# A change to a kernel

A Trainium2 kernel in raw Bass. Each change is traced through the code before it is run; then its result is given, and at the end why.

## The inputs

From the reference program:

~~~python
D_MODEL = 2048
BATCH = 1
SEQ = 256
DEPTH = 1
N_MIXERS = 3
EPS = 1e-6
SB_HEADS = 16
SB_HEAD_DIM = D_MODEL // SB_HEADS
SB_WIDTH = SB_HEADS * SB_HEAD_DIM
Q_BLOCK = 128
GM_CHUNK = 128
GM_GROUPS = 16
GM_WIDTH = D_MODEL
GM_GROUP_DIM = GM_WIDTH // GM_GROUPS
SSD_INNER = 2 * D_MODEL
SSD_HEAD_DIM = 64
SSD_HEADS = SSD_INNER // SSD_HEAD_DIM
SSD_GROUPS = 8
SSD_HPG = SSD_HEADS // SSD_GROUPS
SSD_STATE = 128
SSD_CONV = 4
SSD_CHUNK = 128
SSD_CONV_DIM = SSD_INNER + 2 * SSD_GROUPS * SSD_STATE
SSD_PROJ = SSD_INNER + SSD_CONV_DIM + SSD_HEADS
MLP_HIDDEN = 4 * D_MODEL
N_A = len(range(0, DEPTH, N_MIXERS))
N_B = len(range(1, DEPTH, N_MIXERS))
N_C = len(range(2, DEPTH, N_MIXERS))
DEPTH_2 = 2
MIX = D_MODEL
D_MLA = MIX // 2
D_CONV = MIX - D_MLA
N_HEADS = 8
NOPE_DIM = 128
ROPE_DIM = 64
V_DIM = D_MLA // N_HEADS
QK_DIM = NOPE_DIM + ROPE_DIM
Q_LORA = 512
KV_LORA = 256
ROPE_THETA = 10000.0
CONV_K = 31
_drawn_inputs = setup_inputs
def setup_inputs(seed=0):
    out = dict(first_inputs(seed))
    for name, value in second_inputs(seed + 1).items():
        if name != "x":
            out[name + "_2"] = value
    return out
def setup_inputs(seed=0):
    import zlib
    import numpy as np
    out = dict(_drawn_inputs(seed))
    spreads = {}
    factors = {'norm_mix_g': 3.837,
     'norm_mlp_g': 3.291,
     'sb_q_norm_g': 8.0,
     'sb_k_norm_g': 8.0,
     'ada_b_2': 4.893,
     'norm_g_2': 3.779,
     'q_lat_g_2': 8.0,
     'kv_lat_g_2': 8.0,
     'q_norm_g_2': 8.0,
     'k_norm_g_2': 8.0,
     'glu_b_2': 8.0,
     'dw_b_2': 8.0,
     'conv_ln_g_2': 5.456,
     'conv_ln_b_2': 8.0,
     'b_pw_2': 8.0}
    for name, (base, spread) in spreads.items():
        noise = np.random.default_rng([zlib.crc32(name.encode()), seed]).standard_normal(out[name].shape)
        drawn = base * np.exp(spread * noise) if base else spread * noise
        out[name] = __import__('jax').numpy.asarray(drawn.astype(out[name].dtype))
    for name, factor in factors.items():
        out[name] = (out[name] * factor).astype(out[name].dtype)
    return out
~~~

## The kernel

This version passes the check below. Parts that the changes do not touch are left out, as marked.

~~~python
import numpy as np
import concourse.bass as bass
from concourse import mybir
from collections import defaultdict
from contextlib import ExitStack
F32 = mybir.dt.float32
F32R = mybir.dt.float32r
I32 = mybir.dt.int32
ALU = mybir.AluOpType
ACT = mybir.ActivationFunctionType
AXX = mybir.AxisListType.X
K = 1024
EPS = 1e-6
D = 2048
NR, NH, LA = 5, 4, 3
# ... lines 16 to 18 left out
    def up(self, *name):
        self.n += self.step
        self.value[name] = self.n
        return self.sem, self.step
    def at(self, *name):
        return self.sem, self.value.get(name, 1)
class Banks:
    def __init__(self, P, first, ready, emptied):
        self.P, self.first, self.sem_ready, self.sem_emptied = P, first, ready, emptied
# ... lines 28 to 32 left out
    def ap(self, name):
        return self.P[:, self.first + self.use.get(name, 0) % 4, :]
    def filled(self, name):
        return self.sem_ready[self.use.get(name, 0) % 4], 1
    def ready(self, name):
        n = self.use.get(name, 0)
        return self.sem_ready[n % 4], n // 4 + 1
    def drained(self, name):
        return self.sem_emptied[self.use.get(name, 0) % 4], 1
    def emptied(self, name):
        n = self.use.get(name, 0)
        return self.sem_emptied[n % 4], n // 4 + 1
class Nothing:
    def wait_ge(self, *a, **k):
        return self
# ... lines 48 to 51 left out
        self.g, self.c, self.src, self.r0, self.k0, self.nk, self.c0, self.w = g, c, src, r0, k0, nk, c0, w
        self.first, self.last, self.pair, self.n = first, last, pair, n
        self.halves = g[0] == "z" and c < 4
def build(nc, A, out):
    ctx = ExitStack()
    with ctx:
        sem = lambda n: ctx.enter_context(nc.semaphore(n))
        at = [16640]
        def put(name, shape, dt=F32, off=None, align=32):
            size = int(np.prod(shape[1:])) * 4
            if off is None:
                off = at[0] = (at[0] + align - 1) // align * align
                at[0] += size
            return nc.alloc_sbuf_tensor_at(name, shape, dt, offset=off)
        RAW = put("RAW", [128, NR, 1024])
        WH = put("WH", [128, NH, 1024], F32R)
# ... lines 68 to 75 stand in the diff
        BL = put("BL", [128, 16, 256], F32R)
        oFB = at[0]
        FB = put("FB", [128, 4, 512])
        ACH = put("ACH", [128, 1024], F32R, off=oFB + 4 * K)
        oPB = at[0]
# ... lines 81 to 87 left out
        MOD = put("MOD", [128, 2, 48])
# ... lines 89 to 97 left out
        SCL = put("SCL", [128, 16], off=oCC)
        ST = put("ST", [128, 80])
        GQ = put("GQ", [128, 4])
        oS = (at[0] + 255) // 256 * 256
# ... lines 102 to 113 left out
        SQ = put("SQ", [128, 1024], off=oS + 8 * K)
        V1 = put("V1", [128, 2, 512], off=oS + 12 * K)
        QT1 = put("QT1", [128, 2, 4, 256], off=oS + 16 * K)
        TL = put("TL", [128, 4, 384], off=oS + 24 * K)
        TA = put("TA", [128, 4, 384], off=oS + 30 * K)
        TN = put("TN", [128, 4, 384], off=oS + 36 * K)
        TNH = put("TNH", [128, 4, 384], F32R, off=oS + 24 * K)
        TNL = put("TNL", [128, 4, 384], F32R, off=oS + 36 * K)
# ... lines 122 to 128 stand in the diff
        AG = put("AG", [128, 8, 64], off=oS + 35 * K)
        UT = put("UT", [128, 8, 286], off=oS)
        SQL = put("SQL", [128, 4, 512], off=oS)
        SMG = put("SMG", [128, 2, 1024], off=o2)
        SCG = put("SCG", [128, 2, 1024], off=o2 + 8 * K)
# ... lines 134 to 157 left out
        P = ctx.enter_context(nc.psum_tensor("P", [128, 8, 512], F32))
# ... lines 159 to 161 left out
        rows = [[("norm_mlp_g", 16), ("norm_g_2", 32), ("q_lat_g_2", 8), ("kv_lat_g_2", 4),
# ... lines 163 to 179 left out
        units, done, after, pairs_used, side = [], {}, defaultdict(list), [0, 0], [0]
        opened = {}
        def unit(g, c, src, r0, k0, nk, c0, w, first, last, pair=None):
            if first:
                p = side[0] if pair is None else pair
                side[0] = 1 - p
                opened[g, c] = (p, pairs_used[p])
                pairs_used[p] += 1
            done[g, c] = len(units)
            units.append(Unit(g, c, src, r0, k0, nk, c0, w, first, last, opened[g, c][0], opened[g, c][1]))
# ... lines 190 to 205 left out
        for cs in ((0, 1), (2, 3)):
            for lo, hi in ((0, 12), (12, 16)):
                for c in cs:
                    for k in range(lo, hi, 2):
                        unit("wo", c, A["sb_w_o"][0], k * 128, k, 2, 512 * c, 512, k == 0, k == 14)
        for c in range(4):
            d = done["wo", c]
            after[d] += [("x_add", "wo", c), ("x_square", "wo", c)]
            after[d + 2].append(("x_turn", "m1", 2 * c))
# ... lines 215 to 227 stand in the diff
                    unit(("m2", e), c, A["mlp_w_out"][0], e * 1024 + k * 128, k, 2, 512 * c, 512, k == 0, k == 6)
                if e < 7 or c < 3:
                    after[done[("m2", e), c]].append(("x_add", ("m2", e), c))
                if e == 7 and c < 3:
                    after[done[("m2", e), c]].append(("x_square", ("m2", e), c))
# ... lines 233 to 379 left out
        pair_emptied = [sem("pair_emptied0"), sem("pair_emptied1")]
        T = Banks(P, 4, [sem(f"bank_ready{i}") for i in range(4)], [sem(f"bank_emptied{i}") for i in range(4)])
        half_done, half_of = sem("half_done"), {("m2", 7): 1, ("ob", 0): 2, ("ob", 1): 3}
# ... lines 383 to 388 left out
        tally = lambda n: Tally(sem(n))
        first_h, first_l = tally("first_high"), tally("first_low")
        one_r, ada_h, ada_l, ada_row = tally("ones_rounded"), tally("ada_high"), tally("ada_low"), tally("ada_row")
        un_r, tn_high, tn_low = tally("sum_masks_rounded"), tally("sb_neg_high"), tally("sb_neg_low")
        cols, c_act, angle_d, angle_a = tally("columns"), tally("c_act"), tally("angle_vec"), tally("angle_sin")
        sq_sum, ms, rstd = tally("square_sums"), tally("mean_square"), tally("rstd")
# ... lines 395 to 401 stand in the diff
        q_sq, q_ms, q_rstd, q_rot, rot = tally("q_squares"), tally("q_mean"), tally("q_rstd"), tally("q_rotated"), tally("rotating")
        k_sq, k_ms, k_rs, k_nrm, k_rope = tally("k_squares"), tally("k_mean"), tally("k_rstd"), tally("k_scale"), tally("k_rope")
        rope_zero = tally("rope_rows_cleared")
        mx, ex, rcp, o_high = tally("score_max"), tally("score_exp"), tally("score_recip"), tally("o_high")
        conv_d, x_mid, p_bias, p_gated = tally("conv"), tally("x_half_added"), tally("p_biased"), tally("p_gated")
# ... lines 407 to 413 stand in the diff
            p, n = opened[g, c]
            return pair_emptied[p], n + 1
        def psum(g, c, t, w=512):
            return P[:, 2 * opened[g, c][0] + t, 0:w]
        flat = lambda ap: ap.rearrange("p a b -> p (a b)")
        tiles = lambda ap: ap.rearrange("p (a b) -> p a b", b=128)
        low_of = {"qkv": (AH, AL), "wo": (BH, BL), "m1": (AH, AL)}
# ... lines 421 to 431 left out
        def tensor_program(e):
            def bank(name):
                n = T.take(name)
                if n >= 4:
                    e.wait_ge(T.sem_emptied[n % 4], n // 4)
                return T.ap(name)
            def turn(pb, src, i, kt, last=None):
                for t in range(2):
                    m = e.transpose(pb[:, (2 * i + t) * 128:(2 * i + t + 1) * 128], src[:, t, kt * 128:(kt + 1) * 128], IDN)
                return m
            def x_turn(g, i):
                pb = bank(("x_turn", g, i))
                e.wait_ge(*((s_x1, 16) if (g, i) == ("qkv", 1) else x_ready[g, i // 2]))
                turn(pb, X, 0, 2 * i)
                turn(pb, X, 1, 2 * i + 1).then_inc(*T.filled(("x_turn", g, i)))
            def x_first(k):
                pb = bank(("x_first", k))
                e.wait_ge(s_x[0], 16)
                turn(pb, X, 0, k).then_inc(*T.filled(("x_first", k)))
# ... lines 451 to 466 left out
            def ada_sum(l, pc):
# ... lines 468 to 471 left out
                for i in range(2):
                    pb = bank(("ada", l, pc, i))
                    e.matmul(pb, ONR[:, :], ACH[:, i * 512:(i + 1) * 512], start=True, stop=False)
                    e.matmul(pb, ONR[:, :], ACL[:, slot, i * 512:(i + 1) * 512], start=False, stop=True).then_inc(*T.filled(("ada", l, pc, i)))
            def mod_turn(l):
                pb = bank(("mod", l))
                e.wait_ge(s_mods, 16 * (l + 1))
                e.transpose(pb[:, 0:48], MR[0:48, :], CST[0:48, 0:48]).then_inc(*T.filled(("mod", l)))
            def qk_turn(j, kind):
                e.wait_ge(*qk_done.at(j, kind))
                for hp in range(2):
# ... lines 483 to 485 left out
                    m.then_inc(*T.filled(("qk", j, kind, hp)))
            def sb_scores(j, hp):
                for kind in range(2):
                    e.wait_ge(*T.emptied(("qk", j, kind, hp)))
                for h in (2 * hp, 2 * hp + 1):
# ... lines 491 to 493 left out
                    m.then_inc(*T.filled(("z", j, h)))
            def sb_sums(j, hp):
# ... lines 496 to 502 left out
                for h, pb in zip(heads, pbs):
                    e.matmul(pb[:, 128:256], NGR[:, :], TNH[:, h, 256:384], start=False, stop=False, skip_group_check=True)
                    m = e.matmul(pb[:, 128:256], NGR[:, :], TNL[:, h, 256:384], start=False, stop=True, skip_group_check=True)
                    m.then_inc(*T.filled(("sum", j, h)))
            def sb_out(j, hp):
                pb = bank(("av", j, hp))
                e.wait_ge(*emptied("qkv", 3 * j + 2))
                for i in range(2):
                    h = 2 * hp + i
                    e.wait_ge(*a_mask.at(j, h))
                    o = pb[:, i * 256:(i + 1) * 256]
                    v0, v1 = V1[:, 0, h * 128:(h + 1) * 128], V1[:, 1, h * 128:(h + 1) * 128]
                    e.matmul(o[:, 0:128], v0, TA[:, h, 0:128], start=True, stop=True)
# ... lines 516 to 526 stand in the diff
                for k in range(4):
                    m = e.matmul(pb[:, k * 128:(k + 1) * 128], X[:, t, (4 * q + k) * 128:(4 * q + k + 1) * 128], DG[:, t, :], start=True, stop=True)
                m.then_inc(*T.filled(("h", l, t, q)))
            def glu(l, ct):
                pb = bank(("glu", l, ct))
                U = (U0, U1)[ct // 2 % 2]
                e.wait_ge(*emptied(("z", l), ct // 2))
                turn(pb, U, 0, ct % 2)
                turn(pb, U, 1, 2 + ct % 2).then_inc(*T.filled(("glu", l, ct)))
            def lat_turn(l, c, i):
# ... lines 537 to 540 left out
                turn(pb, src, 1, 2 * i + 1).then_inc(*T.filled(("lat", l, c, i)))
            def att_turn(l, g, which):
# ... lines 543 to 553 left out
                m.then_inc(*T.filled(("tt", l, g, which)))
            def att_scores(l, g, h):
# ... lines 556 to 563 left out
                m.then_inc(*T.filled(("sc", l, g, h)))
# ... lines 565 to 570 left out
            def att_out(l, g):
# ... lines 572 to 579 left out
                m.then_inc(*T.filled(("ao", l, g)))
            def att_back(l, g):
# ... lines 582 to 585 left out
                turn(pb, src, 1, 1).then_inc(*T.filled(("ab", l, g)))
            def ln_mean(l):
                pb = bank(("lnm", l))
                for part in range(2):
                    e.wait_ge(*ln_d.at(l, "sum", part))
                for i, x in enumerate((FB[:, 2, 0:256], FB[:, 3, 0:256], FB[:, 3, 256:512])):
                    m = e.matmul(pb[:, 0:256], ONE, x, start=i == 0, stop=i == 2)
                m.then_inc(*T.filled(("lnm", l)))
            def ln_var(l):
# ... lines 595 to 600 left out
                m.then_inc(*T.filled(("lnv", l)))
            def ln_scale(l):
# ... lines 603 to 606 left out
                m.then_inc(*T.filled(("lnr", l)))
            def gate_row(l):
                pb = bank(("gate", l))
                e.wait_ge(*T.emptied(("mod", l)))
                e.transpose(pb[0:16, 0:128], MOD[:, l, 32:48], IDN).then_inc(*T.filled(("gate", l)))
            def p_turn(l, c, i):
                pb = bank(("pt2", l, c, i))
                e.wait_ge(*p_gated.at(l, c))
# ... lines 615 to 632 stand in the diff
                    e.wait_ge(*T.emptied(("lat", g[1], 4 if g[0] == "q" else 5, k // 2)))
                elif g[0] == "p":
                    e.wait_ge(*ul_low.at(g[1], k // 2))
                elif g[0] == "oa":
                    e.wait_ge(*T.emptied(("ab", g[1], k // 2)))
# ... lines 638 to 647 left out
            e.transpose(pb[:, 0:16], VR[0:16, 0, :], CST[0:16, 0:16]).then_inc(*T.filled(("mix", 0)))
# ... lines 649 to 653 left out
            def enter(n):
                u = units[n]
                if u.first and u.n:
                    e.wait_ge(pair_emptied[u.pair], u.n)
                if u.c == 0:
                    await_rows(u.g, u.k0)
                if n:
                    e.wait_ge(w_low, n + 1)
            def rows(n, k, t):
                u, s = units[n], n % NH
                H, L = low_of[u.g]
                if u.g[0] == "z" and u.c == 0:
                    l, kt = u.g[1], u.k0 + k
                    e.wait_ge(*h_low.at(l, t, kt // 4, kt // 2 % 2 if kt < 4 else 0))
                if n == 0 and t == 0:
                    e.wait_ge(*T.emptied(("x_first", k)))
                    e.wait_ge(*((w_low, 1) if k else first_l.at(0)))
                wh, wl = WH[:, s, k * u.w:(k + 1) * u.w], WL[:, s, k * u.w:(k + 1) * u.w]
                o = P[:, 2 * u.pair + t, 0:u.w]
                xh, xl = H[:, u.k0 + k, t * 128:(t + 1) * 128], L[:, u.k0 + k, t * 128:(t + 1) * 128]
# ... lines 674 to 679 stand in the diff
                        tasks[name](*a)
            def two_by_row(n):
                layer = L0.index(n) if n in L0 else None
                enter(n)
                for k in range(2):
                    rows(n, k, 0)
                if layer is not None:
                    h_turn(layer, 1, 0)
# ... lines 688 to 692 left out
                else:
                    h_turn(layer, 1, 1)
                for i in range(2):
                    rows(n + i, 0, 1)
                    rows(n + i, 1, 1).then_inc(unit_done, 1)
                    side_tasks(n + i)
            for n, u in enumerate(units):
                if n in by_row:
# ... lines 701 to 709 stand in the diff
            def wait_chunk(g, c):
                e.wait_ge(unit_done, done[g, c] + 1)
            scratch_free = []
            def square_sum(scratch, x, total, tally, *name, scale=1.0):
                if scratch_free:
                    e.wait_ge(*scratch_free.pop())
                e.activation(scratch, x, ACT.Square, scale=scale, accum_out=total).then_inc(*tally.up(*name))
                scratch_free.append(tally.at(*name))
            def x_turn(g, i):
                gain = VC[:, 0:16] if g == "qkv" else col["norm_mlp_g"]
                e.wait_ge(*(T.emptied(("mix", 0)) if g == "qkv" else cols.at("rest")))
                if g == "m1":
                    e.wait_ge(unit_done, done["qkv", 11] + 1)
                e.wait_ge(*T.ready(("x_turn", g, i)))
# ... lines 724 to 727 left out
            def x_first(k):
# ... lines 729 to 732 left out
                e.activation(AH[:, k, :], pb[:, 0:256], ACT.Copy, scale=VC[:, k:k + 1]).then_inc(*x_high.up("first", k))
            def w_first(k):
                e.wait_ge(*((raw_second, 16) if k else (raw[0], landed[0])))
                h = slice(512 * k, 512 * k + 512)
                e.activation(WH[:, 0, h], RAW[:, 0, h], ACT.Copy).then_inc(*((w_high, 1) if k else first_h.up(0)))
# ... lines 738 to 748 left out
            def x_end_square(g, t):
# ... lines 750 to 762 left out
            def qk_evict(j, kind):
# ... lines 764 to 770 left out
                m.then_inc(pair_emptied[opened["qkv", 3 * j + kind][0]], 1)
            def v_evict(j):
                wait_chunk("qkv", 3 * j + 2)
# ... lines 774 to 777 left out
                m.then_inc(pair_emptied[opened["qkv", 3 * j + 2][0]], 1)
            def qk_turn(j, kind):
                e.wait_ge(*cols.at("gq"))
                sc = GQ[:, 0:1] if kind == 0 else col["sb_k_norm_g"]
                for hp in range(2):
# ... lines 783 to 786 left out
                    e.activation(flat(QT1[:, kind, 2 * hp:2 * hp + 2, :]), T.ap(name), ACT.Copy, scale=sc).then_inc(*T.drained(name))
            def sb_scores(j, hp):
                for h in (2 * hp, 2 * hp + 1):
# ... lines 790 to 792 left out
                    e.activation(TL[:, h, :], T.ap(("z", j, h))[:, 0:384], ACT.Abs).then_inc(*lnexp.up(j, h, "abs"))
                    e.wait_ge(*lnexp.at(j, h, "abs"))
                    e.activation(TL[:, h, :], TL[:, h, :], ACT.Exp, scale=-1.0).then_inc(*lnexp.up(j, h, "exp"))
                    e.wait_ge(*lnexp.at(j, h, "exp"))
                    e.activation(TL[:, h, :], TL[:, h, :], ACT.Ln, bias=1.0).then_inc(*lnexp.up(j, h, "ln"))
            def sb_high(j, hp):
                if j == 0 and hp == 0:
                    e.wait_ge(s_cst, 16)
                    e.activation(UNR[:, :], UN, ACT.Copy)
                    e.activation(NGR[:, :], NG, ACT.Copy).then_inc(*un_r.up(0))
                for h in (2 * hp, 2 * hp + 1):
                    e.wait_ge(*tn_mask.at(j, h))
                    e.activation(TNH[:, h, :], TN[:, h, :], ACT.Copy).then_inc(*tn_high.up(j, h))
            def sb_sums(j, hp):
                for h in (2 * hp, 2 * hp + 1):
                    e.wait_ge(*T.emptied(("sum", j, h)))
                    e.activation(TA[:, h, :], TA[:, h, :], ACT.Exp).then_inc(*a_exp.up(j, h))
            def sb_out(j, hp):
                e.wait_ge(*T.ready(("av", j, hp)))
# ... lines 812 to 835 stand in the diff
            def h_first(l, t, i):
                e.wait_ge(*(T.emptied(("h", l, t, 0)) if i else h_full.at(l, t)))
                h_high_half(l, t, 2 * i, 2, (l, t, 0, i))
            def h_shift(l, t, q):
                name = ("h", l, t, q)
# ... lines 841 to 843 left out
                for j in range(4):
                    kt = 4 * q + j
                    m = e.activation(FB[:, buffer(t, q), j * 128:(j + 1) * 128], T.ap(name)[:, j * 128:(j + 1) * 128], ACT.Identity,
                                     scale=SCL[:, kt:kt + 1], bias=MOD[:, l, kt:kt + 1])
                m.then_inc(*T.drained(name))
            def h_split(l, t, q):
                e.wait_ge(*T.emptied(("h", l, t, q)))
                h_high_half(l, t, 4 * q, 4, (l, t, q, 0))
            def z_evict(l, c):
                g = ("z", l)
                wait_chunk(g, c)
                drained = (pair_emptied[opened[g, c][0]], 1)
                if c < 4:
                    dst = (U0, U1)[c % 2]
                    if c > 1:
                        e.wait_ge(*T.ready(("glu", l, 2 * c - 3)))
                    e.activation(dst[:, 0, :], psum(g, c, 0), ACT.Copy)
                    e.activation(dst[:, 1, :], psum(g, c, 1), ACT.Copy).then_inc(*drained)
                elif c == 4:
                    e.activation(NQ[:, 0, :], psum(g, c, 0), ACT.Copy)
                    e.activation(NQ[:, 1, :], psum(g, c, 1), ACT.Copy).then_inc(*drained)
# ... lines 865 to 867 left out
                elif c == 5:
# ... lines 869 to 871 left out
                    m.then_inc(*drained)
# ... lines 873 to 882 left out
            def glu(l, ct):
# ... lines 884 to 889 left out
            def lat_turn(l, c, i):
# ... lines 891 to 907 left out
            def k_evict(l, g):
                wait_chunk(("k", l), g)
                e.wait_ge(*lat_r.at(l, 5))
                for t in range(2):
                    for h in range(2):
                        square_sum(FB[:, 3, 0:128], psum(("k", l), g, t)[:, h * 256:h * 256 + 128], ST[:, 32 + 2 * t + h:33 + 2 * t + h], k_sq, l, g, 2 * t + h,
                                   scale=ST[:, 18 + t:19 + t])
# ... lines 915 to 919 left out
            def k_scale(l, g):
                e.wait_ge(*k_nrm.at(l, g))
                for t in range(2):
                    for h in range(2):
                        m = e.activation(KV[:, t, h * 256:h * 256 + 128], psum(("k", l), g, t)[:, h * 256:h * 256 + 128], ACT.Copy,
                                         scale=ST[:, 32 + 2 * t + h:33 + 2 * t + h])
                m.then_inc(pair_emptied[opened[("k", l), g][0]], 1)
            def att_turn(l, g, which):
# ... lines 928 to 941 left out
            def att_scores(l, g, h):
# ... lines 943 to 973 left out
            def gate_row(l):
# ... lines 975 to 977 left out
                e.activation(GR[:, :], T.ap(("gate", l))[0:16, 0:128], ACT.Copy).then_inc(*T.drained(("gate", l)))
                e.wait_ge(*T.emptied(("gate", l)))
                e.dma_start(gates[l, :].rearrange("(r p) -> r p", p=128), GR[:, :]).then_inc(s_row[l], 16)
            def ada_high(l, pc):
                slot = (6 * l + pc) % 2
                if l == 0 and pc == 0:
                    e.activation(ONR[:, :], ONE, ACT.Copy).then_inc(*one_r.up(0))
# ... lines 985 to 988 left out
                e.activation(ACH[:, :], ACC2[:, slot, :], ACT.Copy).then_inc(*ada_h.up(l, pc))
            def ada_row_(l, pc):
# ... lines 991 to 993 left out
                for i in range(2):
                    name, p = ("ada", l, pc, i), 32 * i
                    e.wait_ge(*T.ready(name))
                    e.activation(ROW[p:p + 1, :], T.ap(name)[p:p + 1, :], ACT.Copy).then_inc(*T.drained(name))
# ... lines 998 to 1005 left out
            def p_turn(l, c, i):
                kt = 8 + 4 * c + 2 * i
                e.wait_ge(*T.ready(("pt2", l, c, i)))
                e.activation(flat(BH[:, kt:kt + 2, :]), T.ap(("pt2", l, c, i)), ACT.Copy).then_inc(*p_high.up(l, c, i))
            def high(n):
                i = items.index(("w", n))
                size = units[n].nk * units[n].w
                e.wait_ge(raw[i % NR], landed[i])
                if n >= NH:
# ... lines 1015 to 1021 stand in the diff
            def highs(step):
                for i in split[step]:
                    kind, n = items[i]
                    if kind == "w" and n and n - 2 not in L0:
                        high(n)
            e.dma_start(CST[:, 0:128], A["consts"][:, 0:128]).then_inc(s_idn, 16)
            e.dma_start(VR[0:16, 0, :], A["norm_mix_g"].rearrange("a (r p) -> (a r) p", p=128)).then_inc(s_gain, 16)
# ... lines 1029 to 1037 left out
        def vector_program(e):
            def fma(o, x, s, y, op0, op1):
                return e.scalar_tensor_tensor(out=o, in0=x, scalar=s, in1=y, op0=op0, op1=op1)
            def low(o, x, h):
                return e.tensor_tensor(o, x, h.bitcast(F32), ALU.subtract)
            def scaled_low(L, H, pb, gain, kt, name):
                for k in range(2):
                    m = fma(L[:, kt + k, :], pb[:, k * 256:(k + 1) * 256], gain[:, kt + k:kt + k + 1], H[:, kt + k, :].bitcast(F32), ALU.mult, ALU.subtract)
                m.then_inc(*T.drained(name))
            def x_turn(g, i):
                gain = VC[:, 0:16] if g == "qkv" else col["norm_mlp_g"]
                e.wait_ge(*(T.emptied(("mix", 0)) if g == "qkv" else cols.at("rest")))
                e.wait_ge(*x_high.at(g, i))
                scaled_low(AL, AH, T.ap(("x_turn", g, i)), gain, 2 * i, ("x_turn", g, i))
            def x_first(k):
                h = slice(512 * k, 512 * k + 512)
                e.wait_ge(*((w_high, 1) if k else first_h.at(0)))
                low(WL[:, 0, h], RAW[:, 0, h], WH[:, 0, h]).then_inc(*((w_low, 1) if k else first_l.up(0)))
                e.wait_ge(*x_high.at("first", k))
# ... lines 1057 to 1065 stand in the diff
                if t == 0:
                    e.wait_ge(half_done, half_of[g])
                else:
                    e.wait_ge(unit_done, done[g, 3] + 1)
                if g[0] == "ob":
                    e.wait_ge(*x_mid.at(g[1], 3, 1))
                    m = e.tensor_tensor(FB[:, t, :], part, G[:, 1536:2048], ALU.mult)
# ... lines 1073 to 1079 stand in the diff
                    m.then_inc(*(x_done.up(1, 3, t) if g == ("ob", 1) else x_end.up(g, t)))
            def rms_part(g):
                for c in range(3):
                    e.wait_ge(*sq_sum.at(g, c, 1))
                e.tensor_reduce(ST[:, 72:74], ST[:, 64:72].rearrange("p (a b) -> p a b", b=4)[:, :, 0:3], AXX, ALU.add).then_inc(*ms.up(g, "sum"))
                e.wait_ge(*ms.at(g, "sum"))
                e.tensor_scalar(ST[:, 72:74], ST[:, 72:74], 1.0 / D, EPS, ALU.mult, ALU.add).then_inc(*ms.up(g, "part"))
            def rms_end(g, t):
                e.wait_ge(*sq_sum.at(g, 3, t))
                e.wait_ge(*ms.at(g, "part"))
                fma(ST[:, 60 + t:61 + t], ST[:, 67 + 4 * t:68 + 4 * t], 1.0 / D, ST[:, 72 + t:73 + t], ALU.mult, ALU.add).then_inc(*ms.up(g, t))
            def rms(g):
                e.wait_ge(*sq_sum.at(g, 3, 1))
                e.wait_ge(*ms.at(g, "part"))
                fma(ST[:, 60:62], ST[:, 67:72:4], 1.0 / D, ST[:, 72:74], ALU.mult, ALU.add).then_inc(*ms.up(g))
            def columns():
# ... lines 1096 to 1099 left out
                e.tensor_copy(VC[:, 178:274], pb[:, 256:352]).then_inc(*T.drained(("columns", 0)))
# ... lines 1101 to 1103 left out
            def taps():
                e.wait_ge(*T.ready(("columns", 1)))
                e.wait_ge(s_cst, 16)
                e.tensor_copy(DW[:, :, :, :].rearrange("p a b c -> p (a b c)"), T.ap(("columns", 1))[:, 0:496]).then_inc(*T.drained(("columns", 1)))
# ... lines 1108 to 1113 left out
                chain(e.tensor_scalar(kk, kk, 12582912.0, None, ALU.add), "up")
                chain(e.tensor_scalar(kk, kk, -12582912.0, None, ALU.add), "whole")
                r1, cur = 2 * np.pi, ang
                for i in range(3):
                    part = np.float32(r1)
                    if i < 2:
                        part = np.uint32(part.view(np.uint32) & np.uint32(0xFFFF8000)).view(np.float32)
# ... lines 1121 to 1131 left out
            def mod_turn(l):
                e.wait_ge(*T.ready(("mod", l)))
                e.tensor_tensor(MOD[:, l, :], T.ap(("mod", l))[:, 0:48], col["ada_b_2"][:, 48 * l:48 * l + 48], ALU.add).then_inc(*T.drained(("mod", l)))
            def qk_norm(j, kind):
                o = 8 + 24 * kind
                e.wait_ge(*qk_sq.at(j, kind))
                e.tensor_reduce(ST[:, o:o + 8], SQ[:, :].rearrange("p (a d) -> p a d", d=128), AXX, ALU.add).then_inc(*qk_red.up(j, kind))
                e.wait_ge(*qk_red.at(j, kind))
                e.tensor_scalar(ST[:, o + 8:o + 16], ST[:, o:o + 8], 1.0 / 128, EPS, ALU.mult, ALU.add).then_inc(*qk_ms.up(j, kind))
            def sb_scores(j, hp):
                for h in (2 * hp, 2 * hp + 1):
                    z = T.ap(("z", j, h))[:, 0:384]
                    e.wait_ge(*lnexp.at(j, h, "ln"))
# ... lines 1145 to 1147 left out
                    fma(TN[:, h, :], z, 0.0, TL[:, h, :], ALU.max, ALU.add).then_inc(*T.drained(("z", j, h)))
            def sb_high(j, hp):
# ... lines 1150 to 1152 left out
            def sb_sums(j, hp):
                for h in (2 * hp, 2 * hp + 1):
                    e.wait_ge(*T.ready(("sum", j, h)))
                    e.wait_ge(*T.emptied(("z", j, h)))
                    e.tensor_tensor(TA[:, h, :], T.ap(("sum", j, h))[:, 0:384], TA[:, h, :], ALU.add).then_inc(*T.drained(("sum", j, h)))
            def sb_out(j, hp):
# ... lines 1159 to 1168 stand in the diff
                if l == 0:
                    e.wait_ge(s_row[1], 16)
                fma(SCL[:, :], MOD[:, l, 16:32], 1.0, of("norm_g_2", 16, l), ALU.add, ALU.mult).then_inc(*scl.up(l))
            def h_diag_(l, t):
                e.wait_ge(*rstd.at(("ob", 0) if l else ("m2", 7), t))
                e.tensor_scalar(DG[:, t, :], IDN, ST[:, 74 + t:75 + t], None, ALU.mult).then_inc(*h_diag.up(l, t))
            def h_scale(l, f, kt, name, j):
                return e.tensor_scalar(f[:, j * 128:(j + 1) * 128], T.ap(name)[:, j * 128:(j + 1) * 128], SCL[:, kt:kt + 1], MOD[:, l, kt:kt + 1], ALU.mult, ALU.add)
# ... lines 1177 to 1179 left out
            def h_begin(l, t, i):
# ... lines 1181 to 1185 left out
                m.then_inc(*(T.drained(name) if i else h_full.up(l, t)))
            def h_first(l, t, i):
                e.wait_ge(*h_high.at(l, t, 0, i))
                h_lower(t, FB[:, buffer(t, 0), :], 2 * i, 2 * i, 2).then_inc(*h_low.up(l, t, 0, i))
            def h_split(l, t, q):
                name, f = ("h", l, t, q), FB[:, buffer(t, q), :]
                if on_vector(t, q):
# ... lines 1193 to 1195 left out
                    m.then_inc(*T.drained(name))
                e.wait_ge(*h_high.at(l, t, q, 0))
                h_lower(t, f, 4 * q, 0, 4).then_inc(*h_low.up(l, t, q, 0))
            def pads_(l):
                e.wait_ge(*T.ready(("h", l, 7)))
                e.memset(UT[:, :, 0:30], 0.0).then_inc(*pads.up(l))
# ... lines 1202 to 1204 left out
            def rope_tables(l):
# ... lines 1206 to 1226 left out
            def glu(l, ct):
# ... lines 1228 to 1244 left out
            def lat_turn(l, c, i):
# ... lines 1246 to 1271 left out
            def att_scores(l, g, h):
# ... lines 1273 to 1324 left out
            def ln_centre(l):
# ... lines 1326 to 1330 left out
                for i in range(2):
                    e.wait_ge(*ln_a.at(l, 2 * i + 1))
                    e.tensor_tensor(SQL[:, 2 * i, :], SQL[:, 2 * i, :], SQL[:, 2 * i + 1, :], ALU.add).then_inc(*ln_d.up(l, "pair", i))
                e.wait_ge(*ln_d.at(l, "pair", 1))
                e.tensor_tensor(SQL[:, 0, :], SQL[:, 0, :], SQL[:, 2, :], ALU.add).then_inc(*ln_d.up(l, "squares"))
            def ln_rstd(l):
                e.wait_ge(*T.ready(("lnv", l)))
                e.tensor_scalar(ST[:, 76:78], T.ap(("lnv", l))[:, 0:2], 1.0 / 1024, EPS, ALU.mult, ALU.add).then_inc(*T.drained(("lnv", l)))
            def ln_scale(l):
                e.wait_ge(*T.ready(("lnr", l)))
                rstd = T.ap(("lnr", l))[:, 0:256].rearrange("p (a n) -> p a n", a=1).to_broadcast([128, 4, 256])
                for i in range(2):
                    ca = CA[:, 4 * i:4 * i + 4, :]
                    e.tensor_tensor(ca, ca, rstd, ALU.mult).then_inc(*(T.drained(("lnr", l)) if i else ln_d.up(l, "normed")))
            def ln_act(l, cp):
                e.wait_ge(*ul_high.at(l, cp))
                low(flat(ULL[:, 2 * cp:2 * cp + 2, :]), SQL[:, cp, :], flat(ULH[:, 2 * cp:2 * cp + 2, :])).then_inc(*ul_low.up(l, cp))
            def p_evict(l, c):
                e.wait_ge(unit_done, done[("p", l), c] + 1)
# ... lines 1350 to 1353 left out
                e.tensor_tensor(MP[:, 0, :], psum(("p", l), c, 0), BR[:, c * 512:(c + 1) * 512], ALU.add).then_inc(*p_bias.up(l, c))
                e.tensor_tensor(MP[:, 1, :], psum(("p", l), c, 1), BR[:, c * 512:(c + 1) * 512], ALU.add).then_inc(pair_emptied[opened[("p", l), c][0]], 1)
# ... lines 1356 to 1359 left out
            def p_turn(l, c, i):
                kt = 8 + 4 * c + 2 * i
                e.wait_ge(*p_high.at(l, c, i))
                low(flat(BL[:, kt:kt + 2, :]), T.ap(("pt2", l, c, i)), flat(BH[:, kt:kt + 2, :])).then_inc(*T.drained(("pt2", l, c, i)))
            def o_add(l, part, c):
# ... lines 1365 to 1368 left out
                elif c:
                    e.wait_ge(*x_mid.at(l, c - 1, 1))
                e.wait_ge(unit_done, done[g, c] + 1)
                e.tensor_tensor(FB[:, 0, :], psum(g, c, 0), G[:, c * 512:(c + 1) * 512], ALU.mult)
                e.tensor_tensor(FB[:, 1, :], psum(g, c, 1), G[:, c * 512:(c + 1) * 512], ALU.mult).then_inc(pair_emptied[opened[g, c][0]], 1)
                e.wait_ge(*emptied(g, c))
                for t in range(2):
# ... lines 1376 to 1382 stand in the diff
            def lows(step):
                for i in split[step]:
                    kind, n = items[i]
                    r = RAW[:, i % NR, :]
                    if kind == "w" and n == 0:
                        continue
                    if kind == "w":
                        size = units[n].nk * units[n].w
                        e.wait_ge(w_high, n + 1)
                        low(WL[:, n % NH, 0:size], r[:, 0:size], WH[:, n % NH, 0:size]).then_inc(w_low, 1)
                    else:
                        l, pc, kt = n
# ... lines 1395 to 1402 left out
                        else:
                            e.wait_ge(ada_used, ada_of(l, pc, kt))
                            fma(acc, r, CC[:, kt:kt + 1], acc, ALU.mult, ALU.add).then_inc(ada_used, 1)
            e.memset(FB[:, 0, 0:256], 0.0).then_inc(warm, 1)
            e.wait_ge(*T.ready(("mix", 0)))
            e.tensor_copy(VC[:, 0:16], T.ap(("mix", 0))[:, 0:16]).then_inc(*T.drained(("mix", 0)))
# ... lines 1409 to 1415 left out
        def pool_program(e):
# ... lines 1417 to 1420 left out
            def rms(g):
                e.wait_ge(*ms.at(g))
                power(ST[:, 74:76], ST[:, 60:62], 2).then_inc(*rstd.up(g))
# ... lines 1424 to 1442 left out
            def sb_scores(j, hp):
# ... lines 1444 to 1446 left out
            def sb_sums(j, hp):
# ... lines 1448 to 1471 left out
        def sync_program(e):
            x_in = A["x"][0].rearrange("(t p) d -> p t d", p=128)
            def rows(l):
                e.wait_ge(s_row[l], 16)
                e.wait_ge(unit_done, zend[l])
                e.dma_start(G[:, :], gates[l:l + 1, :].to_broadcast([128, D])).then_inc(s_gate, 16)
                e.dma_start(BR[:, :], A["b_pw_2"][l:l + 1, :].to_broadcast([128, 1024])).then_inc(s_bias, 16)
            def load(i):
# ... lines 1480 to 1497 left out
                else:
                    l, pc, kt = n
# ... lines 1500 to 1529 left out
        T.n = 0
# ... lines 1531 to 1577 left out
~~~

## The check

Each version is built for the chip and then run in the instruction-level simulator with its race detector on. The run must end, and the outputs must be finite and agree with the reference within bounds. A version can fail by a data race, a semaphore race, a deadlock, NaN or inf, wrong values, a read of memory that it has not written, or a refusal by the build. The simulator fills memory that was never written with NaN and refuses most reads of bytes that still belong to an earlier tile. The race detector takes semaphore waits and drains, with what follows from them, as order. Queue order serves between TensorE's matmuls and transposes, except in the row-tile case below; on another engine it does not order a compute instruction's write after an earlier compute instruction's read, whatever the distance. It also counts as data races, when nothing orders them, two engines on one PSUM bank and 32-partition quadrant, reads included; two matmuls from different row tiles of one tiling mode into one bank and quadrant; and two Pool instructions in which different Q7 cores both read or both write the same 16 partitions, the cores being counted from each operand's start partition. A wait on an engine's compute instruction covers its earlier compute instructions. Most reads of SBUF or PSUM bytes last written under another tensor's name are refused, padding included.

## Change 1, to the kernel above

~~~diff
--- before.py
+++ after.py
@@ -68,8 +68,8 @@
         WL = put("WL", [128, NH, 1024], F32R)
         X = put("X", [128, 2, D])
         oA = at[0]
-        AH = put("AH", [128, 16, 256], F32R)
-        AL = put("AL", [128, 16, 256], F32R)
+        AHL = put("AHL", [128, 2, 16, 256], F32R)
+        AH, AL = AHL[:, 0, :, :], AHL[:, 1, :, :]
         oBH = at[0]
         BH = put("BH", [128, 16, 256], F32R)
         oBL = at[0]
@@ -122,7 +122,7 @@
         ROW = put("ROW", [33, 512], off=oS + 42 * K)
         ACC2 = put("ADA", [128, 2, 1024], off=oS + 44 * K)
         ACL = put("ADL", [128, 2, 1024], F32R, off=oS + 44 * K)
-        RN = put("RN", [128, 2, 2, 512], off=oS + 16 * K)
+        HID = put("HID", [128, 4, 2, 256], off=oS + 16 * K)
         VR = put("VR", [128, 3, 128], off=oS + 24 * K)
         DR = put("DR", [31, 2, 1024], off=oS + 26 * K)
         PI = put("PI", [128, 2], I32, off=oS + 34 * K)
@@ -215,13 +215,17 @@
             after[d + 3].append(("x_turn", "m1", 2 * c + 1))
         after[done["wo", 3]] += [("rms_part", "wo"), ("rms", "wo")]
         def m1_units(e):
-            for c in (2 * e, 2 * e + 1):
-                for k in range(0, 16, 2):
-                    unit("m1", c, A["mlp_w_in"][0], k * 128, k, 2, c * 512, 512, k == 0, k == 14)
+            for cs in (((0, 1),) if e == 0 else ()) + tuple((c,) for c in range(4 * e + (2 if e == 0 else 0), 4 * e + 4)):
+                for lo, hi in ((0, 12), (12, 16)):
+                    for c in cs:
+                        for k in range(lo, hi, 4):
+                            unit("m1", c, A["mlp_w_in"][0], k * 128, k, 4, c * 256, 256, k == 0, k == 12)
+            for c in range(4 * e, 4 * e + 4):
                 d = done["m1", c]
                 after[d].append(("hid_evict", c))
-                after[d + 1].append(("hid_turn", c, 0))
-                after[d + 2].append(("hid_turn", c, 1))
+                after[d + 1].append(("hid_split", c))
+            if e == 0:
+                after[done["m1", 2]].append(("rms_square",))
         def m2_units(e):
             for c in range(4):
                 for k in range(0, 8, 2):
@@ -395,7 +399,7 @@
         x_high, x_end, x_gated, h_diag, h_full, h_high, h_low, scl = tally("x_high"), tally("x_end"), tally("x_gated"), tally("h_diag"), tally("h_full"), tally("h_high"), tally("h_low"), tally("mod_scale")
         qk_sq, qk_ms, qk_done, qk_red = tally("qk_squares"), tally("qk_mean"), tally("qk_normed"), tally("qk_reduced")
         lnexp, tn_mask, a_exp, a_mask, bh_high = tally("sb_log"), tally("sb_neg"), tally("sb_exp"), tally("sb_att"), tally("att_high")
-        hid_sq, hid_high, hid_low = tally("hid_square"), tally("hid_high"), tally("hid_low")
+        rstd_sq, hid_part, hid_sq, hid_high, hid_low = tally("rstd_squared"), tally("hid_low_part"), tally("hid_square"), tally("hid_high"), tally("hid_low")
         pads, tabs, sig = tally("pads"), tally("tables"), tally("sigmoid")
         lat_sq, lat_ms, lat_r, lat_high = tally("lat_squares"), tally("lat_mean"), tally("lat_rstd"), tally("lat_high")
         kr_sq, kr_ms, kr_rot = tally("krope_squares"), tally("krope_mean"), tally("krope_rotated")
@@ -407,7 +411,7 @@
         ln_d, ln_a, ln_p, ul_high, ul_low, gact = tally("ln_dve"), tally("ln_square"), tally("ln_rstd"), tally("ul_high"), tally("ul_low"), tally("gate_silu")
         p_high, x_done = tally("p_high"), tally("x_added")
         tallies = [un_r, tn_high, tn_low, first_h, first_l, one_r, ada_h, ada_l, ada_row, cols, c_act, angle_d, angle_a, sq_sum, ms, rstd, x_high, x_end, x_gated, h_diag, h_full, h_high, h_low, scl, qk_sq, qk_ms, qk_done, qk_red,
-                   lnexp, tn_mask, a_exp, a_mask, bh_high, hid_sq, hid_high, hid_low, pads, tabs, sig, lat_sq, lat_ms, lat_r, lat_high,
+                   lnexp, tn_mask, a_exp, a_mask, bh_high, rstd_sq, hid_part, hid_sq, hid_high, hid_low, pads, tabs, sig, lat_sq, lat_ms, lat_r, lat_high,
                    kr_sq, kr_ms, kr_rot, q_sq, q_ms, q_rstd, q_rot, rot, k_sq, k_ms, k_rs, k_nrm, k_rope, rope_zero, mx, ex, rcp, o_high, conv_d, x_mid, p_bias, p_gated,
                    ln_d, ln_a, ln_p, ul_high, ul_low, gact, p_high, x_done]
         def emptied(g, c):
@@ -516,11 +520,6 @@
                     e.matmul(o[:, 128:256], v0, TA[:, h, 128:256], start=True, stop=False)
                     m = e.matmul(o[:, 128:256], v1, TA[:, h, 256:384], start=False, stop=True)
                 m.then_inc(*T.filled(("av", j, hp)))
-            def hid_turn(c, i):
-                pb = bank(("hid", c, i))
-                e.wait_ge(*emptied("m1", c))
-                turn(pb, RN[:, c % 2, :, :], 0, 2 * i)
-                turn(pb, RN[:, c % 2, :, :], 1, 2 * i + 1).then_inc(*T.filled(("hid", c, i)))
             def h_turn(l, t, q):
                 pb = bank(("h", l, t, q))
                 e.wait_ge(*h_diag.at(l, t))
@@ -615,18 +614,21 @@
                 turn(pb, MP, 0, 2 * i)
                 turn(pb, MP, 1, 2 * i + 1).then_inc(*T.filled(("pt2", l, c, i)))
             tasks = dict(x_turn=x_turn, columns=columns, taps=taps, ada_sum=ada_sum, mod_turn=mod_turn, qk_turn=qk_turn, sb_scores=sb_scores, sb_sums=sb_sums, sb_out=sb_out,
-                         hid_turn=hid_turn, h_turn=h_turn, glu=glu, lat_turn=lat_turn, att_turn=att_turn, att_scores=att_scores,
+                         h_turn=h_turn, glu=glu, lat_turn=lat_turn, att_turn=att_turn, att_scores=att_scores,
                          att_flip=att_flip, att_out=att_out, att_back=att_back, ln_mean=ln_mean, ln_var=ln_var, ln_scale=ln_scale,
                          gate_row=gate_row, p_turn=p_turn)
             def await_rows(g, k):
                 if (g, k) == ("qkv", 0):
                     pass
-                elif g in ("qkv", "m1"):
+                elif g == "qkv":
                     e.wait_ge(*T.emptied(("x_turn", g, k // 2)))
+                elif g == "m1":
+                    e.wait_ge(*T.emptied(("x_turn", g, k // 2)))
+                    e.wait_ge(*T.emptied(("x_turn", g, k // 2 + 1)))
                 elif g == "wo":
                     e.wait_ge(*T.emptied(("av", k // 4, k // 2 % 2)))
                 elif g[0] == "m2":
-                    e.wait_ge(*hid_low.at(2 * g[1] + k // 4, k // 2 % 2))
+                    e.wait_ge(*hid_low.at(4 * g[1] + k // 2))
                 elif g[0] == "z":
                     pass
                 elif g[0] in ("q", "k"):
@@ -674,6 +676,17 @@
                 e.matmul(o, xh, wh, start=u.first and k == 0, stop=False)
                 e.matmul(o, xh, wl, start=False, stop=False)
                 return e.matmul(o, xl, wh, start=False, stop=u.last and k == u.nk - 1)
+            def turned_unit(n):
+                u, s = units[n], n % NH
+                for k in range(u.nk):
+                    for i in range(2):
+                        w, o, kt = slice(k * 256 + i * 128, k * 256 + (i + 1) * 128), P[:, 2 * u.pair + i, :], u.k0 + k
+                        last = u.last and k == u.nk - 1
+                        both = lambda: e.matmul(o.rearrange("p (x n) -> p x n", x=2), WH[:, s, w], AHL[:, :, kt, :], start=u.first and k == 0, stop=last, skip_group_check=True)
+                        lower = lambda: e.matmul(o[:, 0:256], WL[:, s, w], AH[:, kt, :], start=False, stop=False, skip_group_check=True)
+                        for f in (lower, both) if last else (both, lower):
+                            m = f()
+                return m
             def side_tasks(n):
                 for name, *a in after[n]:
                     if name in tasks:
@@ -701,9 +714,12 @@
                     two_by_row(n)
                 elif n - 1 not in by_row:
                     enter(n)
-                    for k in range(u.nk):
-                        for t in range(2):
-                            m = rows(n, k, t)
+                    if u.g == "m1":
+                        m = turned_unit(n)
+                    else:
+                        for k in range(u.nk):
+                            for t in range(2):
+                                m = rows(n, k, t)
                     m.then_inc(unit_done, 1)
                     side_tasks(n)
         def scalar_program(e):
@@ -812,24 +828,16 @@
                 kt = 4 * j + 2 * hp
                 e.activation(flat(BH[:, kt:kt + 2, :]), T.ap(("av", j, hp)), ACT.Copy).then_inc(*bh_high.up(j, hp))
             def hid_evict(c):
-                if c == 0:
-                    e.wait_ge(*rstd.at("wo"))
                 wait_chunk("m1", c)
                 if c > 1:
-                    e.wait_ge(*T.ready(("hid", c - 2, 1)))
-                e.activation(RN[:, c % 2, 0, :], psum("m1", c, 0), ACT.Relu, scale=ST[:, 74:75])
-                m = e.activation(RN[:, c % 2, 1, :], psum("m1", c, 1), ACT.Relu, scale=ST[:, 75:76])
-                m.then_inc(pair_emptied[opened["m1", c][0]], 1)
-            def hid_turn(c, i):
-                ee, f = c // 2, (2 * c + i) % 2
-                e.wait_ge(*T.ready(("hid", c, i)))
-                if c:
-                    e.wait_ge(*hid_low.at(c - 1, i))
-                e.activation(FB[:, f, :], T.ap(("hid", c, i)), ACT.Square).then_inc(*T.drained(("hid", c, i)))
+                    e.wait_ge(*emptied("m1", c - 2))
+                p = 2 * opened["m1", c][0]
+                e.activation(HID[:, c % 2, :, :], P[:, p:p + 2, 256:512], ACT.Copy).then_inc(*hid_part.up(c))
+            def hid_split(c):
+                ee, kt = c // 4, 2 * (c % 8)
+                e.wait_ge(*hid_sq.at(c))
                 e.wait_ge(unit_done, (done[("m2", ee - 2), 3] if ee >= 2 else done["wo", 3]) + 1)
-                e.wait_ge(*T.emptied(("hid", c, i)))
-                kt = 8 * (ee % 2) + 4 * (c % 2) + 2 * i
-                e.activation(flat(BH[:, kt:kt + 2, :]), FB[:, f, :], ACT.Copy).then_inc(*hid_high.up(c, i))
+                e.activation(flat(BH[:, kt:kt + 2, :]), FB[:, c % 2, :], ACT.Copy).then_inc(*hid_high.up(c))
             def h_high_half(l, t, kt, n, name):
                 f = FB[:, buffer(t, kt // 4), kt % 4 * 128:(kt % 4 + n) * 128].rearrange("p (k n) -> p k n", k=n)
                 e.activation(AH[:, kt:kt + n, t * 128:(t + 1) * 128], f, ACT.Copy).then_inc(*h_high.up(*name))
@@ -1015,7 +1023,7 @@
                     e.wait_ge(unit_done, n - NH + 1)
                 e.activation(WH[:, n % NH, 0:size], RAW[:, i % NR, 0:size], ACT.Copy).then_inc(w_high, 1)
             tasks = dict(x_turn=x_turn, x_square=x_square, columns=columns, angles=angles, qk_evict=qk_evict, v_evict=v_evict, qk_turn=qk_turn,
-                         sb_scores=sb_scores, sb_high=sb_high, sb_sums=sb_sums, sb_out=sb_out, hid_evict=hid_evict, hid_turn=hid_turn, h_split=h_split, h_first=h_first, h_shift=h_shift, x_end_square=x_end_square, high=high,
+                         sb_scores=sb_scores, sb_high=sb_high, sb_sums=sb_sums, sb_out=sb_out, hid_evict=hid_evict, hid_split=hid_split, h_split=h_split, h_first=h_first, h_shift=h_shift, x_end_square=x_end_square, high=high,
                          z_evict=z_evict, glu=glu, lat_turn=lat_turn, q_evict=q_evict, k_evict=k_evict, k_scale=k_scale, att_turn=att_turn, att_scores=att_scores,
                          att_flip=att_flip, att_back=att_back, ln_centre=ln_centre, ln_act=ln_act, gate_act=gate_act,
                          gate_row=gate_row, ada_high=ada_high, ada_row=ada_row_, mod_load=mod_load, p_turn=p_turn)
@@ -1057,9 +1065,11 @@
                 fma(AL[:, k, :], T.ap(("x_first", k))[:, 0:256], VC[:, k:k + 1], AH[:, k, :].bitcast(F32), ALU.mult, ALU.subtract).then_inc(*T.drained(("x_first", k)))
             def x_add(g, c):
                 e.wait_ge(unit_done, done[g, c] + 1)
+                if g == ("m2", 0) and c == 0:
+                    e.wait_ge(*rstd_sq.at("wo"))
                 for t in range(2):
                     o = X[:, t, c * 512:(c + 1) * 512]
-                    m = e.tensor_tensor(o, o, psum(g, c, t), ALU.add)
+                    m = e.tensor_tensor(o, o, psum(g, c, t), ALU.add) if g == "wo" else fma(o, psum(g, c, t), ST[:, 76 + t:77 + t], o, ALU.mult, ALU.add)
                 m.then_inc(pair_emptied[opened[g, c][0]], 1)
             def x_end_(g, t):
                 o, part = X[:, t, 1536:2048], psum(g, 3, t)
@@ -1073,7 +1083,7 @@
                     m.then_inc(*((pair_emptied[opened[g, 3][0]], 1) if t else x_gated.up(g)))
                     e.wait_ge(*(emptied(g, 3) if t else x_gated.at(g)))
                     part = FB[:, t, :]
-                m = e.tensor_tensor(o, o, part, ALU.add)
+                m = fma(o, part, ST[:, 76 + t:77 + t], o, ALU.mult, ALU.add) if g[0] == "m2" else e.tensor_tensor(o, o, part, ALU.add)
                 if g[0] == "m2" and t:
                     m.then_inc(pair_emptied[opened[g, 3][0]], 1)
                 else:
@@ -1159,10 +1169,20 @@
                 kt = 4 * j + 2 * hp
                 e.wait_ge(*bh_high.at(j, hp))
                 low(flat(BL[:, kt:kt + 2, :]), T.ap(("av", j, hp)), flat(BH[:, kt:kt + 2, :])).then_inc(*T.drained(("av", j, hp)))
-            def hid_turn(c, i):
-                kt = 8 * (c // 2 % 2) + 4 * (c % 2) + 2 * i
-                e.wait_ge(*hid_high.at(c, i))
-                low(flat(BL[:, kt:kt + 2, :]), FB[:, (2 * c + i) % 2, :], flat(BH[:, kt:kt + 2, :])).then_inc(*hid_low.up(c, i))
+            def rms_square():
+                e.wait_ge(*rstd.at("wo"))
+                e.tensor_tensor(ST[:, 76:78], ST[:, 74:76], ST[:, 74:76], ALU.mult).then_inc(*rstd_sq.up("wo"))
+            def hid_evict(c):
+                p = 2 * opened["m1", c][0]
+                v = HID[:, 2 + c % 2, :, :]
+                e.wait_ge(*hid_part.at(c))
+                e.tensor_tensor(v, P[:, p:p + 2, 0:256], HID[:, c % 2, :, :], ALU.add).then_inc(pair_emptied[opened["m1", c][0]], 1)
+                e.wait_ge(*emptied("m1", c))
+                fma(FB[:, c % 2, :], flat(v), 0.0, flat(v), ALU.max, ALU.mult).then_inc(*hid_sq.up(c))
+            def hid_split(c):
+                kt = 2 * (c % 8)
+                e.wait_ge(*hid_high.at(c))
+                low(flat(BL[:, kt:kt + 2, :]), FB[:, c % 2, :], flat(BH[:, kt:kt + 2, :])).then_inc(*hid_low.up(c))
             def mod_scale(l):
                 e.wait_ge(*T.emptied(("mod", l)))
                 e.wait_ge(s_row[l], 16)
@@ -1376,7 +1396,7 @@
                     o = X[:, t, c * 512:(c + 1) * 512]
                     e.tensor_tensor(o, o, FB[:, t, :], ALU.add).then_inc(*(x_done if part else x_mid).up(l, c, t))
             tasks = dict(x_turn=x_turn, x_add=x_add, rms=rms, rms_end=rms_end, x_end=x_end_, h_diag=h_diag_, h_begin=h_begin, h_first=h_first, columns=columns, taps=taps, ada_low=ada_low, mod_turn=mod_turn, qk_norm=qk_norm, sb_scores=sb_scores, sb_high=sb_high, sb_sums=sb_sums,
-                         sb_out=sb_out, hid_turn=hid_turn, mod_scale=mod_scale, h_split=h_split, rms_part=rms_part, pads=pads_, rope_tables=rope_tables,
+                         sb_out=sb_out, rms_square=rms_square, hid_evict=hid_evict, hid_split=hid_split, mod_scale=mod_scale, h_split=h_split, rms_part=rms_part, pads=pads_, rope_tables=rope_tables,
                          glu=glu, z_evict=z_evict, lat_turn=lat_turn, q_rope=q_rope, k_rstd=k_rstd, k_scale=k_scale,
                          att_scores=att_scores, att_recip=att_recip, att_out=att_out, att_back=att_back, conv=conv, ln_sum=ln_sum, ln_centre=ln_centre,
                          ln_rstd=ln_rstd, ln_scale=ln_scale, ln_act=ln_act, p_evict=p_evict, p_turn=p_turn, o_add=o_add)
~~~

### Trace

1. Hunks in order.
- `AHL` [128,2,16,256] replaces `AH` and `AL`, which become slices of it.
- `HID` [128,4,2,256] replaces `RN` at oS+16K.
- `m1_units`: 32 chunks of width 256, units of nk=4, chunks 0 and 1 interleaved; tasks `hid_evict`, `hid_split`, `rms_square`.
- Tallies `rstd_sq` and `hid_part` are added and listed in `tallies`.
- PE: `hid_turn` goes, `await_rows` changes for m1 and m2, `turned_unit` is added.
- ScalarE: new `hid_evict` and `hid_split` over HID, FB and BH.
- VectorE: `x_add` and `x_end_` scale by ST[:,76+t]; `rms_square`, `hid_evict` and `hid_split` are new.

2. Layout. AHL takes 2·16·256·4 = 32768 bytes, the old AH plus AL, so oBH does not move. HID takes 8 KiB at oS+16K..24K, exactly RN's extent. `psum(...)[:, h * 256:...]` already slices an AP, so `AH[:, k, :]` on a slice is ordinary. Every write to the slices stays F32R, under the name AHL that PE reads. Whether left-out lines name RN cannot be seen.

3. Unit counts. Before: 16 chunks × 8 = 128 units of 1024 elements. After: 32 × 4 = 128, with 4·256 = 1024 elements. `size = units[n].nk * units[n].w` in `high` and `lows` still gives 1024, which fits RAW, WH and WL. The RAW load line is left out; Unit carries nk and w for it.

4. Schedule around wo, counting from wo's first unit. wo chunks end at units 13, 15, 29, 31. x_turn m1 tasks 0..7 sit after units 15, 16, 17, 18, 31, 32, 33, 34. m1 starts at 32: c0 k0=0,4,8 are 32..34, c1 is 35..37, c0 k0=12 is 38, c1's last is 39. Does PE wait for a turn it has not issued? k0=8 (unit 34) needs turns 4 and 5, issued after 31 and 32. k0=12 (unit 38) needs 6 and 7, issued after 33 and 34. None is ahead. c1 does not await, but follows c0's same rows.

5. Could ScalarE be stuck in `high` before step 32's turn? `e.wait_ge(unit_done, n - NH + 1)` needs unit 34 or later only for n ≥ 38, six units ahead with four slots. The `split` table is left out; the printed lines show no such lead. Unit 40 (c2) needs c0's pair, released at step 38. A block there would need a high for n ≥ 44 by step 38, again six ahead.

6. `turned_unit` arithmetic. lhsT is `WH[:, s, w]` (128 columns) and rhs is `AHL[:, :, kt, :]`, 2×256 = 512 columns, into one bank. Result: columns 0:256 = WH·AH, 256:512 = WH·AL, and `lower` adds WL·AH into 0:256. Their sum is the old three-term product, now hidden × tokens. For k=3, w reaches 1024, the slot's end. Both operands are F32R and the output is fp32: the Trainium skill's PSUM page allows 512 fp32 per matmul.

7. Written bits. Bank 2·pair+i gets `start` once, on `both` at k=0 of the first unit, covering all 512 columns. The PSUM page says a first matmul clears the bits of its whole bank and writes its elements. Does a second start hit the same bank? i=0 and i=1 use different banks, and interleaved c0 and c1 hold different pairs, so no. On the last k, `lower` runs first and the full-width `both` carries stop. The lambdas run inside their own loop trip, so late binding does nothing.

8. Eviction, ScalarE. `hid_evict(c)` waits for chunk c, reads columns 256:512 of both banks into HID[c%2] and increments `hid_part`. VectorE waits `hid_part.at(c)`, then adds columns 0:256 into HID[2+c%2] and increments the pair. So the two engines' reads of a bank are serial, and the release follows both. PE re-enters only after `pair_emptied`. The add has one PSUM input, which is legal.

9. HID reuse at c=2. HID[0] is rewritten by ScalarE after `emptied("m1", 0)`, which comes from VectorE's read of it. HID[2] is rewritten by VectorE after the fma of c=0 read it: queue order does not serve. That fma raised `hid_sq(0)`, ScalarE's split waited on it and raised `hid_high(0)`, and VectorE's `hid_split(0)` (step 39) waited on that before `hid_evict(2)` (step 43). Ordered. At c=31 the chain is the same.

10. FB reuse. At c=2 VectorE rewrites FB[0]. ScalarE's copy of it is covered by `hid_high(0)`. VectorE's own `low` in `hid_split(0)` also read it. Is there a wait after that read? `e.wait_ge(*emptied("m1", c))` stands before the fma and waits on a VectorE add issued after that `low`; a wait on an instruction covers the earlier ones. Closed. The same wait orders HID's write before the fma reads it. FB[2] and FB[3], aliased by ACH, are not touched.

11. First writes over older users. QT1's readers are PE matmuls before m1; ScalarE has `wait_chunk`, VectorE follows through `hid_part`. Any ScalarE scratch use of FB before c=0 is covered by `hid_part(0)`. Step 39 has split0 before evict1 on both engines, so their mutual waits line up.

12. BH and BL. kt = 2·(c%8): c=0..3 give 0..7, c=4..7 give 8..15, as the old `8 * (ee % 2)` formula did. FB's [i, token] order equals BH[:, kt:kt+2, :]. m2 k0=0,2,4,6 awaits `hid_low(4e + 0..3)`, precisely its two tiles. The write waits for m2 of ee-2, or wo chunk 3, as before. For e's last chunk the split is at d+1; even with m2(e) directly after, k0=6 is unit d+4.

13. Values. relu(r·x)² = r²·relu(x)² with r positive, and fma gives max(v,0)·v. r² is per token, so it commutes with the m2 product and is applied on token rows: `ST[:, 76 + t]`. Every m2 chunk gets it: e<7 or c<3 in `x_add`, ("m2",7) chunk 3 in `x_end_`.

14. ST[:,76:78]. `rms_square` is at m1 chunk 2, after `rstd.at("wo")`. The vector page warns that a per-partition scalar read right behind its writer is stale; `rstd_sq.at("wo")` before the first m2 add orders it. The printed next writer is `ln_rstd`, after m2 and many waits. Pool's later write of 74:76 follows VectorE's `ms` increments. New fmas have at most one PSUM input, and all operands start at partition 0.

15. Removed waits. ScalarE no longer waits `rstd.at("wo")`; its later accumulations in ST come after `hid_sq` waits, which cover VectorE's rms reads. The hid banks leave the rotation, and counts are recomputed from `T.take`. Left-out task placements that might name an m1 chunk number cannot be checked.

16. Weighing. No fault follows from the printed lines. The riskiest new access is VectorE's rewrite of FB[:, c%2, :] behind its own earlier read, closed by `e.wait_ge(*emptied("m1", c))`. What remains is the unseen placement and load lines. The forecast is a pass.

Verdict before the run: it passes the check (chance of passing: 83 in 100).

### Result

The version passed the check. It also gave the right result on a Trainium2 chip.

## Why change 1 passed

A near version read memory that it had not written, or went out of bounds:

~~~text
RuntimeError: Attempt to read data for sbuf tensor AHL_55 (id: 12) accessed memory that's potentially conflicting with
  - AH_53 (line 65, 
~~~

From that version to this one:

~~~diff
--- before.py
+++ after.py
@@ -69,7 +69,6 @@
         X = put("X", [128, 2, D])
         oA = at[0]
-        AH = put("AH", [128, 16, 256], F32R)
-        AL = put("AL", [128, 16, 256], F32R)
-        AHL = put("AHL", [128, 2, 16, 256], F32R, off=oA)
+        AHL = put("AHL", [128, 2, 16, 256], F32R)
+        AH, AL = AHL[:, 0, :, :], AHL[:, 1, :, :]
         oBH = at[0]
         BH = put("BH", [128, 16, 256], F32R)
~~~

PE now reads both halves of the split activations in one operand: `AHL[:, :, kt, :]` in `both`. The writers still use `AH` and `AL`: ScalarE's `AH[:, k, :]`, VectorE's `AL[:, k, :]`, and `scaled_low(AL, AH, ...)`. The check states the deciding rule: most reads of bytes last written under another tensor's name are refused.

The near version allocated `AH` and `AL` separately and laid `AHL` over them with `off=oA`. Its message names exactly that pair: a read of `AHL_55` conflicting with `AH_53`. The present line `AH, AL = AHL[:, 0, :, :], AHL[:, 1, :, :]` makes every such write a write to `AHL`. The size stays 2·16·256·4 = 32768 bytes per partition, so `oBH` stays put. The addresses were the same in both versions, so that refusal concerns names only. The near version on a chip: not run.

The wide matmul is also sound. Its 2·256 = 512 fp32 columns fill one bank, within the limit of the Trainium skill's PSUM page. Only the chunk's first `both` starts each bank. The interleaved chunks 0 and 1 use different pairs, so no second start clears live written bits. The bank reads of ScalarE and VectorE are ordered by `hid_part`, and `pair_emptied` follows both.

The trace in hindsight. The forecast was right. Step 2 decided it: writes to the slices stay "under the name AHL that PE reads", the point on which the near version failed. Steps 7 to 10 close the bank and buffer reuse. Step 16 ranked the FB rewrite as riskiest, and that access is ordered as it said. Step 11's account of QT1's readers, step 5's `split` table, step 3's RAW load and step 15's task placements rested on left-out lines. The pass settles those doubts for the check, and the right result on the chip agrees.

To carry over. When a new operand spans two formerly separate buffers, check that all writers reach those bytes through the same allocated tensor; this checker refuses most reads through an alias of bytes last written under the other name, even at the same offset. For a matmul widened to a full bank, also check that only one start hits that bank per group.
